# A change to a kernel

A Trainium2 kernel in Tile for eight cores. Each change is traced through the code before it is run; then its result is given, and at the end why.

## The inputs

From the reference program:

~~~python
D_MODEL = 1024
BATCH = 1
SEQ = 512
DEPTH = 1
PLE_DIM = 256
EPS = 1e-6
SSD_HEADDIM = 64
SSD_INNER = D_MODEL
SSD_HEADS = SSD_INNER // SSD_HEADDIM
SSD_GROUPS = 2
SSD_STATE = 128
SSD_CONV = 4
SSD_CHUNK = 128
SSD_CONV_CH = SSD_INNER + 2 * SSD_GROUPS * SSD_STATE
CONF_CH = D_MODEL
CONF_KERNEL = 31
OFF_XBC = SSD_INNER
OFF_DT = OFF_XBC + SSD_CONV_CH
OFF_GLU = OFF_DT + SSD_HEADS
OFF_GATE = OFF_GLU + 2 * CONF_CH
N_IN = OFF_GATE + 2 * D_MODEL
N_GROUPS = 4
EXPERTS_PER_GROUP = 8
N_EXPERTS = N_GROUPS * EXPERTS_PER_GROUP
TOP_K = 2
D_EXPERT = 512
MOE_BLOCK = 256
kernel_name = 'hybrid_ssd_conformer_hmoe_block'
~~~

The reference program's inputs, by name, type and shape, before any split over the cores:

~~~text
x: bfloat16 [1, 512, 1024]
p: bfloat16 [1, 1, 512, 256]
norm_mix_g: bfloat16 [1, 1024]
w_in: bfloat16 [1, 1024, 6672]
ssd_conv_w: bfloat16 [1, 4, 1536]
ssd_conv_b: bfloat16 [1, 1536]
ssd_dt_bias: bfloat16 [1, 16]
ssd_a_log: bfloat16 [1, 16]
ssd_d: bfloat16 [1, 16]
ssd_norm_g: bfloat16 [1, 1024]
w_ssd_out: bfloat16 [1, 1024, 1024]
conf_dw_w: bfloat16 [1, 31, 1024]
conf_dw_b: bfloat16 [1, 1024]
conf_ln_g: bfloat16 [1, 1024]
conf_ln_b: bfloat16 [1, 1024]
w_conf_out: bfloat16 [1, 1024, 1024]
w_o: bfloat16 [1, 1024, 1024]
norm_ffn_g: bfloat16 [1, 1024]
router_group_w: bfloat16 [1, 1024, 4]
router_group_b: bfloat16 [1, 4]
router_expert_w: bfloat16 [1, 1024, 32]
router_expert_b: bfloat16 [1, 32]
expert_w_gate: bfloat16 [1, 32, 1024, 512]
expert_w_up: bfloat16 [1, 32, 1024, 512]
expert_w_down: bfloat16 [1, 32, 512, 1024]
norm_ple_g: bfloat16 [1, 1024]
w_ple_gate: bfloat16 [1, 1024, 1024]
w_ple_proj: bfloat16 [1, 256, 1024]
final_norm_g: bfloat16 [1024]
~~~

## The kernel

This version passes the check below.

~~~python
from contextlib import ExitStack
import numpy as np
import concourse.bass as bass
from concourse import mybir
BF = mybir.dt.bfloat16
F16 = mybir.dt.float16
F32 = mybir.dt.float32
I32 = mybir.dt.int32
U32 = mybir.dt.uint32
AF = mybir.ActivationFunctionType
OP = mybir.AluOpType
AX = mybir.AxisListType
SH = ("core_a", "core_b", "hbm")
EPS = 1e-6
CAP = 96
SX = 2.0 ** -6
SC = 2.0 ** -4
SY = 2.0 ** -8
NE = 4
NTH = -(-512 // CAP) - 1
NPE, NDV, NPO = 18, 10, 3
def input_shard_spec():
    return {
        "p": (None, None, SH, None),
        "expert_w_gate": (None, SH, None, None),
        "expert_w_up": (None, SH, None, None),
        "expert_w_down": (None, SH, None, None),
    }
def kernel(tc, ins, outs):
    nc = tc.nc
    V, A, P, T, S = nc.vector, nc.scalar, nc.gpsimd, nc.tensor, nc.sync
    GR = [list(range(8))]
    with ExitStack() as es:
        sb = es.enter_context(tc.sbuf_pool(name="sb", bufs=1))
        ps = es.enter_context(tc.psum_pool(name="ps", bufs=1))
        cur = [0]
        SZ = {BF: 2, F16: 2, F32: 4, I32: 4, U32: 4}
        def al(name, shape, dt, at=None):
            n = SZ[dt]
            for s in shape[1:]:
                n *= s
            n = (n + 31) // 32 * 32
            if at is None:
                off = cur[0]
                cur[0] += n
            else:
                off = at[0]
                at[0] += n
            return sb.tile(shape, dt, name=name, offset=off)
        def acc(name="acc"):
            return ps.tile([128, 512], F32, name=name, tag="acc", bufs=4)
        def tpt(dt, name="tp"):
            return ps.tile([128, 1024], dt, name=name, tag="tp", bufs=2)
        def smt(name="sm"):
            return ps.tile([128, 512], F32, name=name, tag="sm", bufs=2)
        recvG = al("recvG", [128, 8, 2, 64], F16)
        recvC = al("recvC", [128, 8, 64], F16)
        recvY = al("recvY", [128, 8, 64], F16)
        sendG = al("sendG", [128, 8, 2, 64], F16)
        sendC = al("sendC", [128, 8, 64], F16)
        sendY = al("sendY", [128, 8, 64], F16)
        assert cur[0] == 8192
        U = al("U", [128, 4, 1024], F16)
        UG = al("UG", [128, 4, 32], F16)
        recvM = al("recvM", [128, 4, 8, 2, 64], F16)
        ms_at = cur[0]
        msend = al("msend", [128, 4, 8, 2, 64], F16)
        gsrc = al("gsrc", [64, 32], F16)
        us_at = cur[0]
        usrc = al("usrc", [64, 1024], F16)
        fsrc = al("fsrc", [64, 1024], BF)
        idb = al("idb", [128, 128], BF)
        idh = al("idh", [128, 128], F16)
        id32 = al("id32", [128, 128], F32)
        tri32 = al("tri32", [128, 128], F32)
        trib = al("trib", [128, 128], BF)
        on32 = al("on32", [128, 128], F32)
        onb = al("onb", [128, 128], BF)
        onm = al("onm", [128, 128], BF)
        half = al("half", [128, 64], F32)
        iotac = al("iotac", [128, CAP], F16)
        iotaci = al("iotaci", [128, CAP], I32)
        iota32 = al("iota32", [64, 32], F32)
        iota32i = al("iota32i", [64, 32], I32)
        epc = al("epc", [128, 2], F32)
        vrow = al("vrow", [8, 128], BF)
        vrow2 = al("vrow2", [48, 128], BF)
        vecs = al("vecs", [128, 56], F32)
        crow = al("crow", [32, 128], BF)
        crow2 = al("crow2", [15, 128], BF)
        cvec = al("cvec", [128, 32], F32)
        svec = al("svec", [128, 15], F32)
        gexp = al("gexp", [128, 6, 8, 64], BF)
        dtb = al("dtb", [128, 2], BF)
        alog = al("alog", [128, 2], BF)
        dsk = al("dsk", [128, 1], BF)
        rbias = al("rbias", [64, 40], BF)
        wrb = al("wrb", [128, 8, 40], BF)
        wr = al("wr", [128, 8, 40], F32)
        xo_at = cur[0]
        xown = al("xown", [64, 1024], BF)
        xTo = al("xTo", [128, 8, 64], BF)
        pown = al("pown", [64, 256], BF)
        pT = al("pT", [128, 2, 64], BF)
        re0 = cur[0]
        wexp = [(al("wg0", [128, 8, 512], BF), al("wu0", [128, 8, 512], BF), al("wd0", [128, 4, 1024], BF))]
        rx = [cur[0]]
        wso = al("wso", [128, 8, 1024], BF)
        wco = al("wco", [128, 8, 1024], BF)
        woo = al("woo", [128, 8, 1024], BF)
        ry = [cur[0]]
        wple_at = [rx[0] + 24576]
        xta = [al(f"xt{t}", [128, 2, 1024], BF) for t in range(2)]
        xt = [xta[t // 2][:, t % 2, :] for t in range(4)]
        NW = ["ga", "gb", "xs", "B", "C", "z", "g1", "g2"]
        win = {n: al("w_" + n, [128, 8, 128], BF) for n in NW}
        wdt = al("wdt", [128, 8, 2], BF)
        uT = [al(f"uT{k}", [128, 512], F16) for k in range(8)]
        dgc = al("dgc", [128, NPE, 128], BF)
        dgs = al("dgs", [128, 12, 128], BF)
        gpad = al("gpad", [128, 544], F16)
        xpad = [al(f"xpad{i}", [128, 520], F16) for i in range(3)]
        thg = al("thg", [128, 512], F32)
        xbc = [al(f"xbc{i}", [128, 512], F16) for i in range(3)]
        sz = al("sz", [128, 512], F32)
        jnk = al("jnk", [128, 1024], BF, at=[cur[0]])
        jnk2 = al("jnk2", [128, 1024], BF, at=[cur[0] + 2048])
        E = al("E", [128, 4, 2, 128], F16)
        Ea = al("Ea", [128, 3, 2, 128], F16)
        sgm = al("sgm", [128, 8, 128], F32)
        dth = al("dth", [128, 8], BF)
        dtl = al("dtl", [128, 8], BF)
        cvd = al("cvd", [128, 512], F32)
        cvp = al("cvp", [128, 512], F32)
        ptm = al("ptm", [128, 512], F32)
        acol = al("acol", [128, 8], F32)
        cbm = al("cbm", [128, 4, 128], F16)
        dgh = al("dgh", [128, 4, 128], BF, at=[cur[0]])
        dgl = al("dgl", [128, 4, 128], BF, at=[cur[0] + 1024])
        Mm = al("Mm", [128, 4, 2, 128], F16)
        Ct = al("Ct", [128, 3, 2, 128], F16)
        xdt = al("xdt", [128, 4, 2, 64], F16)
        xde = al("xde", [128, 4, 2, 64], F16)
        Bt = al("Bt", [128, 4, 128], F16)
        prevs = al("prevs", [128, 3, 128], F16)
        wsrc = al("wsrc", [128, 512], BF)
        stf = al("stf", [128, 3, 128], F32)
        dtp = al("dtp", [128, 4, 2], F32)
        dtn = al("dtn", [128, 4, 2], F32)
        dtv = al("dtv", [128, 4, 2], F32)
        dtsc = al("dtsc", [128, 4, 2], F32)
        dskf = al("dskf", [128, 1], F32)
        trs = al("trs", [128, 128], F32)
        dta = al("dta", [128, 4, 2], F32)
        ea = al("ea", [128, 2], F32)
        cdec = al("cdec", [128, 4, 2], F32)
        ss = al("ss", [128, 4], F32)
        rst = al("rst", [128, 4], F32)
        ytmp = al("ytmp", [128, 512], F32)
        cvh = al("cvh", [128, 31], F32)
        end_y = cur[0]
        with tc.collective(
            replica_groups=GR,
            shared_outs=[recvG[:], recvY[:], recvC[:], U[:], UG[:], recvM[:]],
            sems=9,
        ) as cc:
            sG, sY, sU, sC, sH, *sM = cc.sems
            V.memset(onb[:], 1.0)
            V.memset(on32[:], 1.0)
            V.memset(half[:], -0.5)
            V.memset(wsrc[:], 0.0)
            P.memset(epc[:, 0:1], EPS)
            P.memset(epc[:, 1:2], EPS * SY * SY)
            def sel(out, src, pat, op, base, cm):
                P.affine_select(out=out[:], in_=src[:], pattern=pat, compare_op=op, fill=0.0, base=base, channel_multiplier=cm)
            sel(idb, onb, [[1, 128]], OP.is_equal, 0, -1)
            sel(id32, on32, [[1, 128]], OP.is_equal, 0, -1)
            sel(tri32, on32, [[1, 128]], OP.is_ge, 0, -1)
            sel(trib, onb, [[1, 128]], OP.is_ge, 0, -1)
            P.iota(iotaci[:], pattern=[[1, CAP]], base=1, channel_multiplier=0)
            P.iota(iota32i[:], pattern=[[1, 32]], base=0, channel_multiplier=0)
            P.memset(wrb[:, :, 4:8], 0.0)
            P.memset(rbias[:, 4:8], -1e30)
            P.memset(gpad[:, 0:30], 0.0)
            for i in range(3):
                P.memset(xpad[i][:, 0:3], 0.0)
            xin = ins["x"][0]
            D = S.dma_start
            D(out=vrow[0:8, :], in_=ins["norm_mix_g"][0].rearrange("(c p) -> c p", p=128))
            for t in range(4):
                D(out=xt[t], in_=xin[t * 128:(t + 1) * 128, :])
            pid = S.partition_id()
            grp = pid // 4
            w = ins["w_in"][0].rearrange("(k p) n -> p k n", p=128)
            col = {
                "z": pid * 128, "xs": pid * 128 + 1024, "B": grp * 128 + 2048, "C": grp * 128 + 2304,
                "ga": pid * 128 + 2576, "gb": pid * 128 + 3600, "g1": pid * 128 + 4624, "g2": pid * 128 + 5648,
            }
            coff = [pid * 128, grp * 128 + 1024, grp * 128 + 1280]
            bulk = []
            def chain(d, depth):
                if len(bulk) >= depth:
                    tc.add_manual_dep(d.ins, bulk[-depth].ins.name, mybir.DependencyInfo(mybir.DependencyClass.Sync, mybir.DependencyReason.DATA), reason="throttle")
                bulk.append(d)
            def ld(out, in_):
                chain(S.dma_start(out=out, in_=in_), 3)
            def lw(n):
                chain(D(out=win[n][:], in_=w[:, :, bass.ds(col[n], 128)]), 4)
            def lcw(i):
                D(out=crow2[4 * i:4 * i + 4, :], in_=ins["ssd_conv_w"][0][:, bass.ds(coff[i], 128)])
            def lcb(i):
                D(out=crow2[12 + i:13 + i, :], in_=ins["ssd_conv_b"][0:1, bass.ds(coff[i], 128)])
            lw("xs")
            D(out=crow[0:31, :], in_=ins["conf_dw_w"][0][:, bass.ds(pid * 128, 128)])
            lw("B")
            D(out=wdt[:], in_=w[:, :, bass.ds(pid * 2 + 2560, 2)])
            D(out=crow[31:32, :], in_=ins["conf_dw_b"][0:1, bass.ds(pid * 128, 128)])
            lw("gb")
            D(out=dtb[:], in_=ins["ssd_dt_bias"][0:1, bass.ds(pid * 2, 2)].to_broadcast([128, 2]))
            lcw(0)
            lcw(1)
            lw("ga")
            D(out=alog[:], in_=ins["ssd_a_log"][0:1, bass.ds(pid * 2, 2)].to_broadcast([128, 2]))
            lcw(2)
            lcb(0)
            lw("C")
            lcb(1)
            lcb(2)
            for h in range(2):
                D(out=dsk[h * 64:(h + 1) * 64, :], in_=ins["ssd_d"][0:1, bass.ds(pid * 2 + h, 1)].to_broadcast([64, 1]))
            lw("z")
            D(out=xown[:], in_=xin[bass.ds(pid * 64, 64), :])
            D(out=pown[:], in_=ins["p"][0, 0])
            lw("g1")
            for i, n in enumerate(["ssd_norm_g", "conf_ln_g", "conf_ln_b"]):
                D(out=vrow2[i * 8:(i + 1) * 8, :], in_=ins[n][0].rearrange("(c p) -> c p", p=128))
            lw("g2")
            for i, n in enumerate(["norm_ffn_g", "norm_ple_g"]):
                D(out=vrow2[24 + i * 8:32 + i * 8, :], in_=ins[n][0].rearrange("(c p) -> c p", p=128))
            D(out=vrow2[40:48, :], in_=ins["final_norm_g"].rearrange("(c p) -> c p", p=128))
            small = [
                (rbias[:, 0:4], ins["router_group_b"][0:1, :].to_broadcast([64, 4])),
                (rbias[:, 8:40], ins["router_expert_b"][0:1, :].to_broadcast([64, 32])),
            ]
            def kv(ap):
                return ap.rearrange("(k p) n -> p k n", p=128)
            for wt, n in [(wco, "w_conf_out"), (wso, "w_ssd_out"), (woo, "w_o")]:
                for hh in range(8):
                    ld(wt[:, hh:hh + 1, :], kv(ins[n][0])[:, hh:hh + 1, :])
                    if small and hh % 2:
                        o_, i_ = small.pop(0)
                        D(out=o_, in_=i_)
            ld(wrb[:, :, 0:4], kv(ins["router_group_w"][0]))
            ld(wrb[:, :, 8:40], kv(ins["router_expert_w"][0]))
            def lexp(e, tl):
                for tt, n, kk in zip(tl, ["expert_w_gate", "expert_w_up", "expert_w_down"], [8, 8, 4]):
                    src = kv(ins[n][0, e])
                    for hh in range(4):
                        sl = slice(hh * kk // 4, (hh + 1) * kk // 4)
                        ld(tt[:, sl, :], src[:, sl, :])
            lexp(0, wexp[0])
            def after(b, a):
                tc.add_manual_dep(b.ins, a.ins.name, mybir.DependencyInfo(mybir.DependencyClass.Sync, mybir.DependencyReason.DATA), reason="order")
            def pw_half(out, in_):
                return P.tensor_tensor(out, in_, half[0:in_.shape[0], 0:in_.shape[1]], OP.pow)
            wsrc_ = [wsrc[:]]
            wu_ = acc("wu")
            def warm(n):
                for i in range(n):
                    T.matmul(wu_[:], lhsT=idb[:], rhs=wsrc_[0], start=True, stop=True)
            warm(11)
            pwi = []
            for t in range(4):
                if t % 2 == 0:
                    A.activation(jnk[:], xt[t], AF.Square, scale=1.0 / 32.0, accum_out=ss[:, t:t + 1])
                else:
                    V.scalar_tensor_tensor(jnk2[:], xt[t], 1.0 / 1024.0, xt[t], OP.mult, OP.mult, accum_out=ss[:, t:t + 1])
                if t % 2:
                    sl = slice(t - 1, t + 1)
                    ad = P.tensor_scalar(ss[:, sl], ss[:, sl], EPS, None, OP.add)
                    if pwi:
                        after(ad, pwi[0])
                    pwi.append(pw_half(rst[:, sl], ss[:, sl]))
                    for tt in (t - 1, t):
                        V.tensor_scalar(dgh[:, tt, :], id32[:], rst[:, tt:tt + 1], None, OP.mult)
                        V.scalar_tensor_tensor(dgl[:, tt, :], id32[:], rst[:, tt:tt + 1], dgh[:, tt, :], OP.mult, OP.subtract)
            pv = acc("pv")
            pvb = pv[:].bitcast(BF)
            T.transpose(pvb[:, 0:8], vrow[:], idb[0:8, 0:8])
            A.copy(vecs[:, 0:8], pvb[:, 0:8])
            warm(2)
            for k in range(8):
                tp = ps.tile([128, 512], F32, name="uf", tag=("tp", "sm")[k % 2], bufs=2)
                for t in range(4):
                    o = tp[:, t * 128:(t + 1) * 128]
                    T.matmul(o, lhsT=xt[t][:, k * 128:(k + 1) * 128], rhs=dgh[:, t, :], start=True, stop=False)
                    T.matmul(o, lhsT=xt[t][:, k * 128:(k + 1) * 128], rhs=dgl[:, t, :], start=False, stop=True)
                if k % 2:
                    V.tensor_scalar(uT[k][:], tp[:], vecs[:, k:k + 1], None, OP.mult)
                else:
                    A.activation(uT[k][:], tp[:], AF.Copy, scale=vecs[:, k:k + 1])
            V.memset(onm[:], 1.0 / 1024.0)
            P.tensor_copy(idh[:], id32[:])
            P.tensor_scalar(trs[:], tri32[:], SC, None, OP.mult)
            P.tensor_copy(iotac[:], iotaci[:])
            P.tensor_copy(iota32[:], iota32i[:])
            pc = smt()
            pcb = pc[:].bitcast(BF)
            T.transpose(pcb[:, 0:32], crow[:], idb[0:32, 0:32])
            A.copy(cvec[:], pcb[:, 0:32])
            A.activation(cvh[:], cvec[:, 0:31], AF.Copy, scale=0.5)
            A.activation(ea[:], alog[:], AF.Exp)
            for k in range(NPE):
                A.activation(dgc[:, k, :], idb[:], AF.Copy, scale=cvh[:, k:k + 1])
            pc2 = smt()
            pcb2 = pc2[:].bitcast(BF)
            T.transpose(pcb2[:, 0:15], crow2[:], idb[0:15, 0:15])
            V.tensor_copy(svec[:], pcb2[:, 0:15])
            for k in range(12):
                V.tensor_scalar(dgs[:, k, :], idb[:], svec[:, k:k + 1], None, OP.mult)
            def proj(names, dep=None):
                o = {n: acc() for n in names}
                for k in range(8):
                    for n in names:
                        mi = T.matmul(o[n][:], lhsT=win[n][:, k, :], rhs=uT[k][:], start=(k == 0), stop=(k == 7))
                        if dep is not None:
                            after(mi, dep)
                            dep = None
                return o
            o1 = proj(["xs", "B"])
            dps = smt()
            for t in range(4):
                for k in range(8):
                    T.matmul(dps[:, t * 2:t * 2 + 2], lhsT=uT[k][:, t * 128:(t + 1) * 128], rhs=wdt[:, k, :], start=(k == 0), stop=(k == 7))
            A.copy(xpad[0][:, 3:515], o1["xs"][:])
            V.tensor_copy(xpad[1][:, 3:515], o1["B"][:])
            V.tensor_tensor(dtp[:], dps[:, 0:8].rearrange("p (c h) -> p c h", h=2), dtb[:].unsqueeze(1).to_broadcast([128, 4, 2]), OP.add)
            A.activation(dtv[:], dtp[:], AF.Softplus)
            V.scalar_tensor_tensor(dta[:], dtv[:], -1.0, ea[:].unsqueeze(1).to_broadcast([128, 4, 2]), OP.mult, OP.mult)
            V.tensor_scalar(dtsc[:], dtv[:], SX, None, OP.mult)
            V.tensor_scalar(dskf[:], dsk[:], SX * SC, None, OP.mult)
            o2 = proj(["gb", "ga"])
            A.activation(thg[:], o2["gb"][:], AF.Tanh, scale=0.5)
            V.scalar_tensor_tensor(gpad[:, 30:542], thg[:], 1.0, o2["ga"][:], OP.add, OP.mult)
            o3 = proj(["C"])
            V.tensor_copy(xpad[2][:, 3:515], o3["C"][:])
            def tap(eng, dst, k, first):
                if first:
                    eng.tensor_scalar(dst[:], gpad[:, k:k + 512], cvh[:, k:k + 1], None, OP.mult)
                elif eng is V:
                    eng.scalar_tensor_tensor(dst[:], gpad[:, k:k + 512], cvh[:, k:k + 1], dst[:], OP.mult, OP.add)
                else:
                    eng.tensor_scalar(ptm[:], gpad[:, k:k + 512], cvh[:, k:k + 1], None, OP.mult)
                    eng.tensor_tensor(dst[:], dst[:], ptm[:], OP.add)
            for k in range(NPE + NDV, 31):
                tap(P, cvp, k, k == NPE + NDV)
            dfl = dta[:].rearrange("p c h -> p (c h)")
            V.tensor_copy(dth[:], dfl)
            V.tensor_tensor(dtl[:], dfl, dth[:], OP.subtract)
            sp = smt()
            T.matmul(sp[:, 0:8], lhsT=trib[:], rhs=dth[:], start=True, stop=False)
            T.matmul(sp[:, 0:8], lhsT=trib[:], rhs=dtl[:], start=False, stop=True)
            V.tensor_copy(acol[:], sp[:, 0:8])
            for cp in range(2):
                sg = acc("acs")
                for j in range(4):
                    for part in (dth, dtl):
                        T.matmul(sg[:, j * 128:(j + 1) * 128], lhsT=part[:, cp * 4 + j:cp * 4 + j + 1].to_broadcast([128, 128]), rhs=trib[:], start=(part is dth), stop=(part is dtl))
                for j in range(4):
                    V.tensor_scalar(sgm[:, cp * 4 + j, :], sg[:, j * 128:(j + 1) * 128], acol[:, cp * 4 + j:cp * 4 + j + 1], 0.0, OP.subtract, OP.min)
                last_exp = A.activation(E[:, cp * 2:cp * 2 + 2, :, :], sgm[:, cp * 4:cp * 4 + 4].rearrange("p (c h) l -> p c h l", h=2), AF.Exp)
                sv = sg[:].rearrange("p (c h l) -> p c h l", c=2, h=2)
                A.activation(cdec[:, cp * 2:cp * 2 + 2].unsqueeze(3), sv[:, :, :, 127:128], AF.Exp)
                if cp == 0:
                    A.activation(Ea[:, 0], sv[:, 1], AF.Exp)
                else:
                    last_exp = A.activation(Ea[:, 1:3], sv, AF.Exp)
            for i in range(3):
                cv = acc("cv")
                for k in range(4):
                    T.matmul(cv[:], lhsT=dgs[:, i * 4 + k, :], rhs=xpad[i][:, k:k + 512], start=(k == 0), stop=(k == 3))
                sil = A.activation(xbc[i][:], cv[:], AF.Silu, bias=svec[:, 12 + i:13 + i])
                after(sil, last_exp)
            o4 = proj(["z"])
            after(A.activation(sz[:], o4["z"][:], AF.Silu), last_exp)
            cvc = acc("cvc")
            def conv(lo, hi):
                for k in range(lo, hi):
                    T.matmul(cvc[:], lhsT=dgc[:, k, :], rhs=gpad[:, k:k + 512], start=(k == 0), stop=(k == NPE - 1))
            def gate(i, n, dep=None):
                og = proj([n], dep)[n]
                A.activation(sendG[:, :, i, :], og[:].rearrange("p (s t) -> p s t", s=8), AF.Tanh, scale=0.5)
            conv(0, NPE // 2)
            xsT, BT, CT = xbc
            tx = tpt(F16)
            for c in range(4):
                T.transpose(tx[:, c * 128:(c + 1) * 128], xsT[:, c * 128:(c + 1) * 128], idh[:])
            V.tensor_tensor(
                xdt[:].rearrange("p c h q -> p (c h) q"), tx[:, 0:512].rearrange("p (j q) -> p j q", q=64),
                dtsc[:].rearrange("p c h -> p (c h)").unsqueeze(2).to_broadcast([128, 8, 64]), OP.mult)
            V.tensor_tensor(
                xde[:].rearrange("p c h q -> p (c h) q"), xdt[:].rearrange("p c h q -> p (c h) q"),
                E[:, :, :, 127:128].rearrange("p c h o -> p (c h) o").to_broadcast([128, 8, 64]), OP.mult)
            tb = tpt(F16)
            for c in range(3):
                T.transpose(tb[:, c * 128:(c + 1) * 128], BT[:, c * 128:(c + 1) * 128], idh[:])
            A.copy(Bt[:, 0:3, :], tb[:, 0:384].rearrange("p (c n) -> p c n", c=3))
            cb = acc("cb")
            for c in range(4):
                T.matmul(cb[:, c * 128:(c + 1) * 128], lhsT=BT[:, c * 128:(c + 1) * 128], rhs=CT[:, c * 128:(c + 1) * 128], start=True, stop=True)
            V.tensor_tensor(cbm[:], cb[:].rearrange("p (c l) -> p c l", c=4), trs[:].unsqueeze(1).to_broadcast([128, 4, 128]), OP.mult)
            for h in range(2):
                V.tensor_tensor(Mm[:, :, h, :], E[:, :, h, :], cbm[:], OP.mult)
                V.scalar_tensor_tensor(Ct[:, :, h, :], Ea[:, :, h, :], SC, CT[:, 128:512].rearrange("p (c l) -> p c l", c=3), OP.mult, OP.mult)
            pv2_ = tpt(BF)
            T.transpose(pv2_[:, 0:48], vrow2[:], idb[0:48, 0:48])
            A.copy(vecs[:, 8:56], pv2_[:, 0:48])
            for i, r in enumerate([1, 4, 5, 6, 2, 3]):
                P.tensor_copy(gexp[:, i], vecs[:, r * 8:r * 8 + 8].unsqueeze(2).to_broadcast([128, 8, 64]))
            tpx = tpt(BF)
            for k in range(8):
                T.transpose(tpx[:, k * 64:(k + 1) * 64], xown[:, k * 128:(k + 1) * 128], idb[0:64, 0:64])
            A.copy(xTo[:].rearrange("p c t -> p (c t)"), tpx[:, 0:512])
            tpp = tpt(BF)
            for k in range(2):
                T.transpose(tpp[:, k * 64:(k + 1) * 64], pown[:, k * 128:(k + 1) * 128], idb[0:64, 0:64])
            A.copy(pT[:].rearrange("p c t -> p (c t)"), tpp[:, 0:128])
            P.tensor_copy(wr[:], wrb[:])
            conv(NPE // 2, NPE)
            for k in range(NPE, NPE + NDV):
                tap(V, cvd, k, k == NPE)
            V.tensor_tensor(cvd[:], cvd[:], cvp[:], OP.add)
            V.scalar_tensor_tensor(sendC[:].rearrange("p s t -> p (s t)"), cvc[:], cvec[:, 31:32], cvd[:], OP.add, OP.add)
            inc = cc.remote_dma_broadcast_einops(recvC[:], sendC[:], remote_sem=sC, rearrange="R p S f -> S p R f")
            cc.wait_inc(sC, inc, acquire=[recvC[:]])
            st = smt()
            for c in range(3):
                T.matmul(st[:, c * 128:(c + 1) * 128], lhsT=Bt[:, c, :], rhs=xde[:, c].rearrange("p h q -> p (h q)"), start=True, stop=True)
            V.tensor_copy(stf[:, 0, :], st[:, 0:128])
            for c in range(1, 3):
                for h in range(2):
                    hs = slice(h * 64, h * 64 + 64)
                    V.scalar_tensor_tensor(stf[:, c, hs], stf[:, c - 1, hs], cdec[:, c, h:h + 1], st[:, c * 128 + h * 64:c * 128 + h * 64 + 64], OP.mult, OP.add)
            V.tensor_copy(prevs[:], stf[:])
            yp = acc("yp")
            for c in range(4):
                for h in range(2):
                    o = yp[h * 64:(h + 1) * 64, c * 128:(c + 1) * 128]
                    T.matmul(o, lhsT=xdt[:, c, h, :], rhs=Mm[:, c, h, :], start=True, stop=(c == 0))
                    if c:
                        T.matmul(o, lhsT=prevs[:, c - 1, h * 64:(h + 1) * 64], rhs=Ct[:, c - 1, h, :], start=False, stop=True)
            V.scalar_tensor_tensor(ytmp[:], xsT[:], dskf[:, 0:1], yp[:], OP.mult, OP.add)
            V.scalar_tensor_tensor(sendY[:].rearrange("p s t -> p (s t)"), ytmp[:], SY / (SX * SC), sz[:], OP.mult, OP.mult)
            inc = cc.remote_dma_broadcast_einops(recvY[:], sendY[:], remote_sem=sY, rearrange="R p S f -> S p R f")
            cc.wait_inc(sY, inc, acquire=[recvY[:]])
            gate(0, "g1")
            yy = [ry[0]]
            F = lambda n, dt=F32, shape=None: al(n, shape or [128, 8, 64], dt, at=yy)
            xc = F("xc"); xg = F("xg"); xc2 = F("xc2", BF); tln = F("tln"); cact = F("cact", F16)
            ysq = F("ysq", BF); yg = F("yg", F16)
            gs1 = F("gs1"); m1 = F("m1"); m2 = F("m2"); mix = F("mix", F16)
            assert yy[0] - ry[0] <= 20480 + 512
            yy = [ry[0]]
            hg = F("hg"); hg16 = F("hg16", F16); hsq = F("hsq", BF)
            yy = [ry[0]]
            xe = F("xe", F16, [128, 8, NE, CAP]); Sel = F("Sel", F16, [128, 4, NE, CAP]); SelT = F("SelT", F16, [CAP, NE, 512])
            hgt = F("hgt", F16, [128, 4, CAP]); hdn = F("hdn", BF, [128, 4, CAP])
            hgt2 = F("hgt2", F16, [128, 4, CAP]); hdn2 = F("hdn2", BF, [128, 4, CAP])
            yex = [F(f"yex{e}", F16, [CAP, 1024]) for e in range(NE)]
            e1_at = yy[0]
            yy = [ry[0]]
            h2 = F("h2"); h2g = F("h2g", BF); h2s = F("h2s", BF); pv2 = F("pv2", F32, [64, 1]); pr2 = F("pr2", F32, [64, 1]); pd = F("pd", F32, [64, 64]); pbs = F("pbs", F32, [128, 64])
            lg2 = F("lg2"); tg2 = F("tg2"); h3 = F("h3"); h3g = F("h3g", BF); h3s = F("h3s", BF)
            rt3 = F("rt3", F32, [64, 1]); rr3 = F("rr3", F32, [64, 1])
            assert yy[0] <= e1_at
            yy = [e1_at]
            for e in (1, 2):
                wexp.append((F(f"wg{e}", BF, [128, 8, 512]), F(f"wu{e}", BF, [128, 8, 512]), F(f"wd{e}", BF, [128, 4, 1024])))
                lexp(e, wexp[e])
                if e == 1:
                    late = len(bulk) - 2
            hT = F("hT")
            lnv = F("lnv", F32, [64, 1]); lnr = F("lnr", F32, [64, 1]); lnd = F("lnd", F32, [64, 64])
            yv = F("yv", F32, [64, 1]); yr = F("yr", F32, [64, 1]); yd = F("yd", F32, [64, 64])
            G4h = F("G4h", F16, [128, 4, 4]); msk = F("msk", BF, [128, 4, 4]); posh = F("posh", F16, [128, 4, 4]); wc = F("wc", F32, [CAP, 4])
            cntf = F("cntf", F32, [128, 1 + NTH]); thr = F("thr", F32, [128, NTH]); cnti = F("cnti", I32, [128, 4])
            rt = F("rt", F32, [64, 1]); rr = F("rr", F32, [64, 1]); lgt = F("lgt", F32, [64, 40])
            gm8 = F("gm8", F32, [64, 8]); gi8 = F("gi8", U32, [64, 8]); gif = F("gif", F32, [64, 8])
            em = F("em", F32, [64, 32]); gmask = F("gmask", F32, [64, 4]); e8 = F("e8", F32, [64, 8]); ei8 = F("ei8", U32, [64, 8]); eif = F("eif", F32, [64, 8])
            gth = F("gth", F32, [64, 4]); gnum = F("gnum", F32, [64, 4]); gden = F("gden", F32, [64, 4]); gs = F("gs", F32, [64, 1]); gp = F("gp", F32, [64, 2])
            vd = F("vd", F32, [64, 1]); vt = F("vt", F32, [64, 1]); gB = F("gB", F32, [64, 32]); gA = F("gA", F32, [64, 32])
            rbf = F("rbf", F32, [64, 40])
            pw = al("pw", [128, 512], F32, at=[xo_at])
            SelT2 = al("SelT2", [CAP, NE, 512], F16, at=[us_at])
            ms_ = [ms_at]
            yex2 = [al(f"yo{e}", [CAP, 1024], F16, at=ms_) for e in range(NE)]
            ovf = al("ovf", [128, 8, 512], F16, at=[0])
            for i in range(NTH):
                P.memset(thr[:, i:i + 1], float(CAP * (i + 1)))
            print("SBUF", ry[0], e1_at, end_y, yy[0])
            H2 = [slice(0, 4), slice(4, 8)]
            def rstd_col(sq, eps, v, r, name, dep=None):
                t = smt(name)
                for k in range(8):
                    ri = T.matmul(t[0:64, 0:1], lhsT=sq[:, k, :], rhs=onm[:, 0:1], start=(k == 0), stop=(k == 7))
                    if dep is not None:
                        after(ri, dep)
                        dep = None
                A.activation(v[:], t[0:64, 0:1], AF.Identity, bias=epc[0:64, eps:eps + 1])
                pw_half(r[:], v[:])
            def bc_row(r, dg, name):
                V.tensor_scalar(dg[:], id32[0:64, 0:64], r[:, 0:1], None, OP.mult)
                b = smt(name + "b")
                T.matmul(b[:, 0:64], lhsT=on32[0:64, :], rhs=dg[:], start=True, stop=True)
                return b[:, 0:64]
            def rstd_row(sq, eps, v, r, dg, name, dep=None):
                rstd_col(sq, eps, v, r, name, dep)
                return bc_row(r, dg, name)
            def bc(ap, n):
                return ap.unsqueeze(1).to_broadcast([128, n, 64])
            mn = smt("mn")
            for k in range(8):
                mni = T.matmul(mn[:, 0:64], lhsT=onm[:], rhs=recvC[:, k, :], start=(k == 0), stop=(k == 7))
            for q in H2:
                V.tensor_tensor(xc[:, q], recvC[:, q], bc(mn[:, 0:64], 4), OP.subtract)
                A.activation(xc2[:, q], xc[:, q], AF.Square)
            V.tensor_tensor(xg[:], xc[:], gexp[:, 4], OP.mult)
            rstd_col(xc2, 0, lnv, lnr, "ln")
            gate(1, "g2", mni)
            inc = cc.remote_dma_broadcast_einops(recvG[:], sendG[:], remote_sem=sG, rearrange="R p S g f -> S p R g f")
            cc.wait_inc(sG, inc, acquire=[recvG[:]])
            lnb = bc_row(lnr, lnd, "ln")
            ygi = V.tensor_tensor(yg[:], recvY[:], gexp[:, 0], OP.mult)
            A.activation(ysq[:], recvY[:], AF.Square)
            rstd_col(ysq, 1, yv, yr, "yss")
            for q in H2:
                after(V.tensor_tensor(tln[:, q], xg[:, q], bc(lnb, 4), OP.mult), ygi)
                V.tensor_tensor(tln[:, q], tln[:, q], gexp[:, 5, q], OP.add)
                A.activation(cact[:, q], tln[:, q], AF.Silu)
            def mm64(wt, rhs, name, nk=8):
                o = []
                for hf in range(2):
                    t = acc(name)
                    for d in range(4):
                        for k in range(nk):
                            T.matmul(t[:, d * 64:(d + 1) * 64], lhsT=wt[:, k, (hf * 4 + d) * 128:(hf * 4 + d + 1) * 128], rhs=rhs[:, k, :], start=(k == 0), stop=(k == nk - 1))
                    o.append(t[:, 0:256].rearrange("p (c t) -> p c t", c=4))
                return o
            ys = mm64(wso, yg, "ys")
            yb = bc_row(yr, yd, "yss")
            V.scalar_tensor_tensor(gs1[:], recvG[:, :, 0, :], 1.0, bc(yb, 8), OP.add, OP.mult)
            yc = mm64(wco, cact, "yc")
            for i, q in enumerate(H2):
                V.tensor_tensor(m1[:, q], ys[i], gs1[:, q], OP.mult)
            for i, q in enumerate(H2):
                V.scalar_tensor_tensor(m2[:, q], recvG[:, q, 1, :], 1.0, yc[i], OP.add, OP.mult)
                V.tensor_tensor(mix[:, q], m1[:, q], m2[:, q], OP.add)
            ho = mm64(woo, mix, "ho")
            for i, q in enumerate(H2):
                V.scalar_tensor_tensor(hT[:, q], ho[i], 0.5, xTo[:, q], OP.mult, OP.add)
                V.tensor_tensor(hg[:, q], hT[:, q], gexp[:, 1, q], OP.mult)
                A.activation(hsq[:, q], hT[:, q], AF.Square)
                A.copy(hg16[:, q], hg[:, q])
            rxx = [rx[0]]
            wexp.append((al("wg3", [128, 8, 512], BF, at=rxx), al("wu3", [128, 8, 512], BF, at=rxx), al("wd3", [128, 4, 1024], BF, at=rxx)))
            wpl = al("wpl", [128, 8, 1024], BF, at=rxx)
            wpp = al("wpp", [128, 2, 1024], BF, at=rxx)
            rstd_col(hsq, 0, rt, rr, "tl")
            P.tensor_copy(rbf[:], rbias[:])
            tl2 = smt("tl2")
            for k in range(8):
                T.matmul(tl2[0:64, 0:40], lhsT=hg[:, k, :], rhs=wr[:, k, :], start=(k == 0), stop=(k == 7))
            V.scalar_tensor_tensor(lgt[:], tl2[0:64, 0:40], rr[:, 0:1], rbf[:], OP.mult, OP.add)
            tu = tpt(F16, "tu")
            for k in range(8):
                T.transpose(tu[0:64, k * 128:(k + 1) * 128], hg16[:, k, :], idh[:])
            A.activation(usrc[:], tu[0:64, :], AF.Copy, scale=rr[:, 0:1])
            inc = cc.remote_dma_broadcast_einops(U[:], usrc[:], remote_sem=sU, repeat="R (a p) f -> S (R p) a f", sizes={"p": 16})
            cc.wait_inc(sU, inc, acquire=[U[:]])
            V.max(gm8[:], lgt[:, 0:8])
            V.max_index(gi8[:], gm8[:], lgt[:, 0:8])
            V.tensor_copy(gif[:], gi8[:])
            V.tensor_scalar(gmask[:], iota32[:, 0:4], gif[:, 0:1], -1e30, OP.not_equal, OP.mult)
            V.tensor_tensor(em[:].rearrange("p (g e) -> p g e", g=4), lgt[:, 8:40].rearrange("p (g e) -> p g e", g=4), gmask[:].unsqueeze(2).to_broadcast([64, 4, 8]), OP.add)
            V.max(e8[:], em[:])
            V.tensor_tensor(vd[:], e8[:, 0:1], e8[:, 1:2], OP.subtract)
            V.max_index(ei8[:], e8[:], em[:])
            V.tensor_copy(eif[:], ei8[:])
            P.tensor_scalar(gth[:], lgt[:, 0:4], gm8[:, 0:1], None, OP.subtract)
            A.activation(gth[:], gth[:], AF.Tanh, scale=0.5)
            P.tensor_scalar(gnum[:], gth[:], 1.0, None, OP.add)
            P.tensor_scalar(gden[:], gth[:], -1.0, 1.0, OP.mult, OP.add)
            V.reciprocal(gden[:], gden[:])
            P.tensor_tensor(gnum[:], gnum[:], gden[:], OP.mult)
            P.tensor_tensor(gnum[:, 0:2], gnum[:, 0:2], gnum[:, 2:4], OP.add)
            P.tensor_tensor(gs[:], gnum[:, 0:1], gnum[:, 1:2], OP.add)
            A.activation(vt[:], vd[:], AF.Tanh, scale=-0.5)
            V.tensor_scalar(gA[:], iota32[:], eif[:, 0:1], None, OP.is_equal)
            V.scalar_tensor_tensor(gB[:], iota32[:], eif[:, 1:2], gA[:], OP.is_equal, OP.add)
            gai = V.scalar_tensor_tensor(gA[:], iota32[:], eif[:, 1:2], gA[:], OP.is_equal, OP.subtract)
            after(V.reciprocal(gp[:, 0:1], gs[:]), gai)
            V.scalar_tensor_tensor(gA[:], gA[:], vt[:, 0:1], gB[:], OP.mult, OP.add)
            V.tensor_scalar(gsrc[:], gA[:], gp[:, 0:1], 0.5, OP.mult, OP.mult)
            inc = cc.remote_dma_broadcast_einops(UG[:], gsrc[:], remote_sem=sH, repeat="R (a p) f -> S (R p) a f", sizes={"p": 16})
            cc.wait_inc(sH, inc, acquire=[UG[:]])
            wu_ = acc("wu")
            wsrc_[0] = wexp[0][0][:, 0, :]
            warm(14)
            pidv = V.partition_id()
            ug4 = UG[:, :, bass.ds(pidv * 4, 4)]
            mski = V.tensor_scalar(msk[:], ug4, 0.0, None, OP.is_gt)
            V.tensor_copy(G4h[:], ug4)
            pp = smt("pp")
            for a in range(4):
                T.matmul(pp[:, a * 4:a * 4 + 4], lhsT=trib[:], rhs=msk[:, a, :], start=True, stop=(a == 0))
                for b in range(a):
                    T.matmul(pp[:, a * 4:a * 4 + 4], lhsT=onb[:], rhs=msk[:, b, :], start=False, stop=(b == a - 1))
            for b in range(4):
                T.matmul(pp[:, 16:20], lhsT=onb[:], rhs=msk[:, b, :], start=(b == 0), stop=(b == 3))
            V.tensor_tensor(posh[:].rearrange("p a e -> p (a e)"), pp[:, 0:16], msk[:].rearrange("p a e -> p (a e)"), OP.mult)
            lexp(3, wexp[3])
            ld(wpp[:], kv(ins["w_ple_proj"][0]))
            for hh in range(8):
                ld(wpl[:, hh:hh + 1, :], kv(ins["w_ple_gate"][0])[:, hh:hh + 1, :])
            for d in bulk[late:late + 3]:
                after(d, mski)
            V.reduce_max(cntf[:, 0:1], pp[:, 16:20], axis=AX.X)
            V.tensor_tensor(cntf[:, 1:1 + NTH], thr[:], cntf[:, 0:1].to_broadcast([128, NTH]), OP.is_lt)
            V.reduce_sum(cntf[:, 0:1], cntf[:, 1:1 + NTH], axis=AX.X)
            V.tensor_copy(cnti[:, 0:1], cntf[:, 0:1])
            after(P.memset(ovf[:], 0.0), mski)
            def moe_round(SelT, yex):
                for a in range(4):
                    V.tensor_tensor(Sel[:, a], iotac[:].unsqueeze(1).to_broadcast([128, NE, CAP]), posh[:, a, :].unsqueeze(2).to_broadcast([128, NE, CAP]), OP.is_equal)
                for dh in range(2):
                    os_ = [acc("xe") for d in range(4)]
                    for a in range(4):
                        for d in range(4):
                            T.matmul(os_[d][:, 0:NE * CAP], lhsT=U[:, a, (dh * 4 + d) * 128:(dh * 4 + d + 1) * 128], rhs=Sel[:, a].rearrange("p e c -> p (e c)"), start=(a == 0), stop=(a == 3))
                    for d in range(4):
                        f = xe[:, dh * 4 + d].rearrange("p e c -> p (e c)")
                        if d % 2:
                            V.tensor_copy(f, os_[d][:, 0:NE * CAP])
                        else:
                            A.copy(f, os_[d][:, 0:NE * CAP])
                for e in range(NE):
                    tS = tpt(F16, "tS")
                    for a in range(4):
                        T.transpose(tS[0:CAP, a * 128:(a + 1) * 128], Sel[:, a, e, :], idh[:])
                    V.tensor_copy(SelT[:, e].rearrange("c (r a u) -> c a r u", r=8, a=4), tS[0:CAP, 0:512].rearrange("c (a r u) -> c a r u", a=4, r=8))
                wps = smt("wps")
                for e in range(NE):
                    for a in range(4):
                        T.matmul(wps[0:CAP, e:e + 1], lhsT=Sel[:, a, e, :], rhs=G4h[:, a, e:e + 1], start=(a == 0), stop=(a == 3))
                V.tensor_copy(wc[:], wps[0:CAP, 0:4])
                def gate_up(e):
                    wg, wu, wd = wexp[e]
                    og, ou = acc("og"), acc("ou")
                    for f in range(4):
                        for k in range(8):
                            T.matmul(og[:, f * CAP:(f + 1) * CAP], lhsT=wg[:, k, f * 128:(f + 1) * 128], rhs=xe[:, k, e, :], start=(k == 0), stop=(k == 7))
                    for f in range(4):
                        for k in range(8):
                            T.matmul(ou[:, f * CAP:(f + 1) * CAP], lhsT=wu[:, k, f * 128:(f + 1) * 128], rhs=xe[:, k, e, :], start=(k == 0), stop=(k == 7))
                    sg_, hd_ = (hgt, hdn) if e % 2 == 0 else (hgt2, hdn2)
                    A.activation(sg_[:].rearrange("p f c -> p (f c)"), og[:, 0:4 * CAP], AF.Silu)
                    V.tensor_tensor(hd_[:].rearrange("p f c -> p (f c)"), ou[:, 0:4 * CAP], sg_[:].rearrange("p f c -> p (f c)"), OP.mult)
                def down(e):
                    wd = wexp[e][2]
                    hd_ = hdn if e % 2 == 0 else hdn2
                    for hh in range(2):
                        oy = acc("oy")
                        for f in range(4):
                            T.matmul(oy[0:CAP, :], lhsT=hd_[:, f, :], rhs=wd[:, f, hh * 512:(hh + 1) * 512], start=(f == 0), stop=(f == 3))
                        if hh:
                            V.tensor_scalar(yex[e][:, hh * 512:(hh + 1) * 512], oy[0:CAP, :], wc[:, e:e + 1], None, OP.mult)
                        else:
                            A.activation(yex[e][:, hh * 512:(hh + 1) * 512], oy[0:CAP, :], AF.Copy, scale=wc[:, e:e + 1])
                gate_up(0)
                for e in range(1, NE):
                    gate_up(e)
                    down(e - 1)
                down(NE - 1)
            def combine(SelT, yex, d):
                o = acc("cmb")
                for e in range(NE):
                    T.matmul(o[:], lhsT=yex[e][:, d * 128:(d + 1) * 128], rhs=SelT[:, e, :], start=(e == 0), stop=(e == NE - 1))
                return o
            moe_round(SelT, yex)
            nr = nc.values_load(cnti[0:1, 0:1], min_val=0, max_val=NTH)
            with tc.If(nr > 0):
                with tc.For_i(0, nr, 1) as i:
                    V.tensor_scalar(posh[:], posh[:], -float(CAP), None, OP.add)
                    moe_round(SelT2, yex2)
                    for d in range(8):
                        o = combine(SelT2, yex2, d)
                        V.tensor_tensor(ovf[:, d], o[:], ovf[:, d], OP.add)
            for d in range(8):
                o = combine(SelT, yex, d)
                p = d // 2
                V.tensor_tensor(msend[:, p, :, d % 2, :], o[:].rearrange("q (r f) -> q r f", r=8), ovf[:, d].rearrange("q (r f) -> q r f", r=8), OP.add)
                if d % 2:
                    inc = cc.remote_dma_broadcast_einops(recvM[:, p], msend[:, p], remote_sem=sM[p], rearrange="R p S c f -> S p R c f")
                    cc.wait_inc(sM[p], inc, acquire=[recvM[:, p]])
            pps = acc("pps")
            for d in range(8):
                for k in range(2):
                    T.matmul(pps[:, d * 64:(d + 1) * 64], lhsT=wpp[:, k, d * 128:(d + 1) * 128], rhs=pT[:, k, :], start=(k == 0), stop=(k == 1))
            A.activation(pw[:], pps[:], AF.Copy, scale=0.5)
            wu_ = acc("wu")
            warm(4)
        fin = al("fin", [64, 8, 1024], BF, at=[re0])
        with tc.collective(replica_groups=GR, shared_outs=[fin[:]], sems=1) as cc:
            (sF,) = cc.sems
            mo = []
            for hf in range(2):
                mt = acc("mo")
                mo.append(mt[:, 0:256].rearrange("p (c t) -> p c t", c=4))
                for p in range(2):
                    for r in range(8):
                        lmo = T.matmul(mt[:, p * 128:(p + 1) * 128], lhsT=idh[:], rhs=recvM[:, hf * 2 + p, r].rearrange("p c f -> p (c f)"), start=(r == 0), stop=(r == 7))
            for q in H2:
                V.tensor_tensor(h2[:, q], mo[q.start // 4], hT[:, q], OP.add)
                V.tensor_tensor(h2g[:, q], h2[:, q], gexp[:, 2, q], OP.mult)
                A.activation(h2s[:, q], h2[:, q], AF.Square)
            pb = rstd_row(h2s, 0, pv2, pr2, pd, "sp2", lmo)
            V.tensor_copy(pbs[:], pb)
            pg = mm64(wpl, h2g, "pg")
            pwv = pw[:].rearrange("p (c t) -> p c t", c=8)
            for i, q in enumerate(H2):
                V.tensor_tensor(lg2[:, q], pg[i], bc(pbs[:], 4), OP.mult)
                A.activation(tg2[:, q], lg2[:, q], AF.Tanh, scale=0.5)
                V.scalar_tensor_tensor(tg2[:, q], tg2[:, q], 1.0, pwv[:, q], OP.add, OP.mult)
                V.tensor_tensor(h3[:, q], tg2[:, q], h2[:, q], OP.add)
                A.activation(h3s[:, q], h3[:, q], AF.Square)
                (V if i else P).tensor_tensor(h3g[:, q], h3[:, q], gexp[:, 3, q], OP.mult)
            rstd_col(h3s, 0, rt3, rr3, "s3")
            tf = [tpt(BF, "tf") for i in range(2)]
            for k in range(8):
                T.transpose(tf[k // 4][0:64, (k % 4) * 128:(k % 4 + 1) * 128], h3g[:, k, :], idb[:])
            V.tensor_scalar(fsrc[:, 0:512], tf[0][0:64, 0:512], rr3[:, 0:1], None, OP.mult)
            A.activation(fsrc[:, 512:1024], tf[1][0:64, 0:512], AF.Copy, scale=rr3[:, 0:1])
            inc = cc.remote_dma_broadcast_einops(fin[:], fsrc[:], remote_sem=sF, repeat="R p f -> S p R f")
            cc.wait_inc(sF, inc, acquire=[fin[:]])
        if True:
            S.dma_start(out=outs[0][0].rearrange("(r p) f -> p r f", p=64), in_=fin[:])
~~~

## The check

Each version is built for the chip and then run in the instruction-level simulator with its race detector on. The run must end, and the outputs must be finite and agree with the reference within bounds. A version can fail by a data race, a semaphore race, a deadlock, NaN or inf, wrong values, a read of memory that it has not written, or a refusal by the build. The simulator fills memory that was never written with NaN and refuses most reads of bytes that still belong to an earlier tile. Tile gives a tile its slot at its first write; tiles of one tag take their slots in the order in which the code first writes them, while other ready work may be reordered; a deadlock over slots is found when the kernel is built.

## Change 1, to the kernel above

~~~diff
--- before.py
+++ after.py
@@ -2,6 +2,8 @@
 import numpy as np
 import concourse.bass as bass
 from concourse import mybir
+from concourse.libnrt import ArmIdentity
+from concourse.replica_groups import get_dma_mask_from_physical
 BF = mybir.dt.bfloat16
 F16 = mybir.dt.float16
 F32 = mybir.dt.float32
@@ -17,6 +19,7 @@
 SC = 2.0 ** -4
 SY = 2.0 ** -8
 NE = 4
+ARMS = 512
 NTH = -(-512 // CAP) - 1
 NPE, NDV, NPO = 18, 10, 3
 def input_shard_spec():
@@ -710,6 +713,7 @@
             wu_ = acc("wu")
             warm(4)
         fin = al("fin", [64, 8, 1024], BF, at=[re0])
+        ids = [ArmIdentity(k, n=ARMS) for k in range(ARMS)]
         with tc.collective(replica_groups=GR, shared_outs=[fin[:]], sems=1) as cc:
             (sF,) = cc.sems
             mo = []
@@ -740,7 +744,13 @@
                 T.transpose(tf[k // 4][0:64, (k % 4) * 128:(k % 4 + 1) * 128], h3g[:, k, :], idb[:])
             V.tensor_scalar(fsrc[:, 0:512], tf[0][0:64, 0:512], rr3[:, 0:1], None, OP.mult)
             A.activation(fsrc[:, 512:1024], tf[1][0:64, 0:512], AF.Copy, scale=rr3[:, 0:1])
-            inc = cc.remote_dma_broadcast_einops(fin[:], fsrc[:], remote_sem=sF, repeat="R p f -> S p R f")
-            cc.wait_inc(sF, inc, acquire=[fin[:]])
+            for arm in tc.SwitchCoreId([mybir.EngineType.Pool], n=ARMS):
+                rank = arm.logical % 8
+                chip = {a.logical: a.pa for a in ids if a // 128 == arm // 128}
+                root = chip[arm.logical - rank]
+                masks = [get_dma_mask_from_physical(chip[arm.logical - rank + r].phys, root.phys) for r in range(8)]
+                cc.remote_dma(fin[:, rank, :], fsrc[:], remote_sem=sF, pid=root.pnc, routing_id=root.rid, dma_engine_mask=masks[rank])
+                if rank == 0:
+                    cc.wait_inc(sF, sum(bin(m).count("1") for m in masks), acquire=[fin[:]])
         if True:
             S.dma_start(out=outs[0][0].rearrange("(r p) f -> p r f", p=64), in_=fin[:])
~~~

### Trace

1. The hunks, in order.
 - The imports add `ArmIdentity` and `get_dma_mask_from_physical`. They touch no memory.
 - `ARMS = 512` is a Python constant.
 - `ids = [ArmIdentity(k, n=ARMS) for k in range(ARMS)]` is a build-time list, placed after `fin = al("fin", [64, 8, 1024], BF, at=[re0])`.
 - The last hunk replaces the all-to-all broadcast of `fsrc` into `fin` and its wait on `sF` by a 512-arm switch on the Pool engine. Each arm holds one `cc.remote_dma` into `fin[:, rank, :]`. Only arms with `rank == 0` hold a `wait_inc`. The closing `S.dma_start` from `fin` is unchanged.

2. Names. Where do `.logical`, `.pa`, `.phys`, `.pnc`, `.rid` and the `//` operator of an identity come from? They belong to imported library classes whose lines are not printed, and the Trainium skill does not say what they hold. The same goes for whether `arm` from `tc.SwitchCoreId` compares with `a // 128`. This stays open, and the verdict does not rest on it.

3. The arm arithmetic, by hand.
 - The arm with logical 0: `rank = 0 % 8 = 0`, `chip` holds logical 0 to 127, and `root = chip[0]`.
 - The arm with logical 5: `rank = 5`, `root = chip[0]`, and `masks` is built over logical 0 to 7.
 - The arm with logical 259: 259 // 128 = 2, so the keys are 256 to 383; `rank = 3` and `root = chip[256]`.
 - The arm with logical 511: the keys are 384 to 511; `rank = 7` and `root = chip[504]`.

 Since 128 is a multiple of 8, no group of eight straddles two dictionaries and no key is missing. The indices close on `arm.logical - rank + r`.

4. Shapes. `fsrc` is `[64, 1024]` BF. `fin[:, rank, :]` is 64 partitions by 1024 BF, 2048 bytes a partition, at byte `re0 + 2048*rank`. For rank 0 that is `re0` to `re0+2047`; for rank 7 it is `re0+14336` to `re0+16383`. The eight senders fill eight disjoint stripes of the root's `fin`, so the writes do not overlap. Both sides are SBUF, which DMA can reach.

5. Source readiness. `fsrc[:, 0:512]` is written by `V.tensor_scalar` and `fsrc[:, 512:1024]` by `A.activation`. The remote DMA reads the whole of `fsrc[:]`, and Tile tracks the tile's writers, so the Pool arm has both to wait for. Pool's earlier neighbours, the `h3g` half on `P` and `pw_half(rr3...)`, touch other bytes. No order is missing on the send side.

6. Semaphore count on the root. A sender of rank r uses `masks[r]`. The root waits for `sum(bin(m).count("1") for m in masks)`. Is that the total that arrives? If each engine in a mask raises `sF` by one, as the skill's DMA page describes for completion, eight senders give exactly the sum of the eight popcounts. For example, two engines each would give 16. The root includes its own send, because the arm with `rank == 0` also executes `cc.remote_dma`. Intermediate values cannot satisfy the wait, since it asks for the whole total. How `remote_dma` itself raises `remote_sem` is not printed, but the sum is consistent with the masks it passes. Nothing here points to a hang or to a wait that is met early on core 0.

7. Semaphores on the other cores. All sends go to `pid=root.pnc`. On ranks 1 to 7 no send raises `sF` and no `wait_inc` is executed, so these cores do not block in their arms for stripes that never come. That removes a deadlock, but it also means that the block removed in the diff had two effects on those cores, the delivery of eight stripes and the acquisition of `fin`, and both are gone. What replaces them?

8. Who writes `fin` on rank 3? In its arm, `cc.remote_dma(fin[:, rank, :], fsrc[:], ..., pid=root.pnc, ...)` names `fin` only as an address on the root. It does not write local bytes. `fin` is named in `shared_outs=[fin[:]]`, which lists it as a destination; no printed line writes data there. So on seven of eight cores `fin` has no writer between its `al(...)` and its use.

9. Who reads it? `S.dma_start(out=outs[0][0].rearrange("(r p) f -> p r f", p=64), in_=fin[:])` stands under `if True:`, outside the switch. Each core executes it over all of `[64, 8, 1024]`. On rank 0 this is well formed: eight stripes have landed and were acquired. On rank 3 it reads 64 partitions by 16384 bytes that nobody wrote under that name.

10. What do those bytes hold? `fin` starts at `re0`, where `wexp[0]` starts. `wg0` is 8*512*2 = 8192 bytes a partition and `wu0` another 8192, so `fin` covers exactly both tiles on partitions 0 to 63. Their last readers are `gate_up(0)` (again inside the overflow loop) and the closing `warm(4)`, whose `wsrc_[0]` is `wexp[0][0][:, 0, :]`. Rank 3 therefore finds its expert's gate and up weights, bytes of an earlier tile. The simulator refuses most reads of bytes that still belong to an earlier tile. If taking `fin` into the collective as a shared output resets them, they would be unwritten memory, filled with NaN. If neither check fired, the result would be finite weights in place of 512 rows of output.

11. Can dependency tracking hide this? Tile sees `acquire=[fin[:]]` in the rank 0 arms and may order the store after the whole switch. That orders instructions and does not bring data to ranks 1 to 7. Could it be that only the root's output is compared? The store still runs on the other seven, and the read itself is a fault in the simulator whatever is compared. Whether those cores' checks are active is not in the printed lines, which leaves some chance of a pass.

12. Remaining places. The send could land before the root has finished with `wg0`. The second `tc.collective` over the same `GR` still opens before the sends with `shared_outs=[fin[:]]`, and the senders' data depend on `recvM`, which the root sends before its final `warm(4)`; the opening of the collective is the line that has to protect this, as it did for the broadcast. PSUM is not touched by the diff.

13. Weighing. The fault met on every schedule is the unconditional store reading `fin` on ranks 1 to 7, where no write precedes it and the bytes belong to `wg0` and `wu0`. NaN or wrong values in those cores' outputs are the same fault seen later. The unseen helper classes might make the build refuse, with lower weight. The forecast is a refused read of memory that still holds another tile's data, with a smaller chance that only the root counts and the version passes.

Verdict before the run: it reads memory that it has not written, or goes out of bounds (chance of passing: 27 in 100).

### Result

The version read memory that it had not written, or went out of bounds.

~~~text
concourse.bass_interp.WorkerFailure: Worker process crashed during simulation: 2 (exit code 1), 3 (exit code 1), 5 (exit code 1), 7 (exit code 1)
Worker 2 raised RuntimeError: Attempt to read data for sbuf tensor fin_2246 (id: 213) accessed memory that's potentially conflicting with
- wg0_145 (line 52, id: 51)
- wu0_146 (line 52, id: 52)
~~~

## Trying a fix

Steps 8 to 10 found this: workers 2, 3, 5 and 7 are non-root ranks whose unconditional `S.dma_start` reads `fin_2246`, still the bytes of `wg0_145` and `wu0_146`. Only rank 0 may store, and the Pool switch's root arm already holds the matching `wait_inc`.

~~~diff
--- before.py
+++ after.py
@@ -753,4 +753,3 @@
                 if rank == 0:
                     cc.wait_inc(sF, sum(bin(m).count("1") for m in masks), acquire=[fin[:]])
-        if True:
-            S.dma_start(out=outs[0][0].rearrange("(r p) f -> p r f", p=64), in_=fin[:])
+                    P.dma_start(out=outs[0][0].rearrange("(r p) f -> p r f", p=64), in_=fin[:])
~~~

The store now runs only on the root, after that arm's count for all eight stripes, and on Pool, the one engine the switch names. Other ranks never read `fin`. The main risk is that outputs of ranks 1 to 7 are compared too and stay unwritten. Smaller risks are a refusal of a plain DMA inside an arm and an unproved mask count. A gather to one root makes a root-only output the likelier intent. Chance of passing: 66 in 100.

The patched version passed the check.

The pass confirms that the refused read is gone and that this check accepts a store by rank 0 alone; the patched version was not run on a chip. The patch cures the fault and gives up the SP queue for the store, which Pool now issues. The try says that workers 2, 3, 5 and 7 read `fin_2246`, but the message gives "Worker 2 raised RuntimeError"; for the others it gives only "exit code 1".

## Why change 1 failed

The rule, from the check's description, is that most reads of bytes that still belong to an earlier tile are refused. A wait protects a reader only on the core where data arrives. Before the change, the broadcast filled `fin` on all eight cores and each declared its own `cc.wait_inc`, so the unconditional store was sound everywhere.

On a chip (not run) the other cores would store expert weights or leftovers into their own output. Whether that spoils the result depends on whose output counts, which is not printed; the passing version has only rank 0 store.

The trace in hindsight. The forecast was right, and steps 8 to 10 decided it.

A clause of step 12 is false. Step 12 says `recvM`, "which the root sends before its final `warm(4)`": `recvM` is the receive buffer, filled by every core's `msend`; the root sends its share of it.

Step 6 rested on unprinted code for how `remote_dma` raises `sF`; the patched version keeps that total and those masks and passed, which settles it for the simulator, as it does step 2's doubt about the identity names. Step 11 doubted whether the checks of the other cores are active: the error raised by worker 2 shows that the check was active there. Step 12's doubt about early landing concerns lines that the patched version keeps, and it passed with the race detector on, so the check found no fault there.

To carry over. When a broadcast to all cores becomes a send to one root, check, core by core, that every later read of the destination finds bytes written there, by the send that its wait counts or by the core itself. A core that gets neither must not run the read.
